# A change to a kernel

A Trainium2 kernel in raw Bass. Each change is traced through the code before it is run; then its result is given, and at the end why.

## The inputs

From the reference program:

~~~python
D_MODEL = 1024
BATCH = 1
SEQ = 256
DEPTH = 2
GRID_W = 64
CTX_LEN = 256
HEAD_DIM = 64
AXIS_DIM = HEAD_DIM // 2
ROPE_THETA = 10000.0
EPS = 1e-6
Q_BLOCK = 128
N_MOD = 6
GLA_HEADS = 4
GLA_DK = 64
GLA_DV = 128
GLA_GATE_RANK = 16
GLA_GATE_NORM = 16.0
GLA_CHUNK = 64
ATT_HEADS = 8
ATT_KV_HEADS = 2
SWA_HEADS = 16
SWA_KV_HEADS = 2
SWA_WINDOW = 128
MOE_GROUPS = 4
MOE_EXPERTS_PER_GROUP = 4
MOE_TOPK = 2
D_EXPERT = 256
EVEN_WIDTHS = (GLA_HEADS * GLA_DK, GLA_HEADS * GLA_DK, GLA_HEADS * GLA_DV, GLA_HEADS * GLA_DV,
               2 * GLA_GATE_RANK, ATT_HEADS * HEAD_DIM, ATT_KV_HEADS * HEAD_DIM, ATT_KV_HEADS * HEAD_DIM)
EVEN_IN = sum(EVEN_WIDTHS)
EVEN_MIX = GLA_HEADS * GLA_DV + ATT_HEADS * HEAD_DIM
ODD_Q = SWA_HEADS * HEAD_DIM
ODD_KV = SWA_KV_HEADS * HEAD_DIM
ODD_IN = ODD_Q + 2 * ODD_KV
ODD_MIX = ODD_Q
N_EVEN = (DEPTH + 1) // 2
N_ODD = DEPTH // 2
DEPTH_2 = 4
N_MIXERS = 4
RMS_EPS = 1e-6
NEG_INF = -1e30
TINY = 1e-30
A_HEADS = D_MODEL // HEAD_DIM
def setup_inputs(seed=0):
    out = dict(first_inputs(seed))
    for name, value in second_inputs(seed + 1).items():
        if name != "x":
            out[name + "_2"] = value
    return out
def setup_inputs(seed=0):
    import zlib
    import numpy as np
    out = dict(_drawn_inputs(seed))
    spreads = {}
    factors = {'norm_mix': 2.797,
     'gla_gate_b': 2.914,
     'gla_out_norm': 5.802,
     'att_q_norm': 8.0,
     'att_k_norm': 8.0,
     'swa_sink': 8.0,
     'swa_q_norm': 8.0,
     'swa_k_norm': 8.0,
     'router_group_b': 55.698,
     'router_expert_b': 18.489,
     'a_cmp_pos_k_2': 14.43,
     'b_sub_gain_2': 29.808,
     'norm_ffn': 3.551,
     'norm_post_2': 4.157}
    for name, (base, spread) in spreads.items():
        noise = np.random.default_rng([zlib.crc32(name.encode()), seed]).standard_normal(out[name].shape)
        drawn = base * np.exp(spread * noise) if base else spread * noise
        out[name] = jnp.asarray(drawn.astype(out[name].dtype))
    for name, factor in factors.items():
        out[name] = (out[name] * factor).astype(out[name].dtype)
    return out
~~~

## The kernel

This version passes the check below. Parts that the changes do not touch are left out, as marked.

~~~python
from contextlib import ExitStack
import numpy as np
import concourse.bass as bass
from concourse import mybir
F32 = mybir.dt.float32
F32R = mybir.dt.float32r
U32 = mybir.dt.uint32
ACT = mybir.ActivationFunctionType
ALU = mybir.AluOpType
AX = mybir.AxisListType
P = 128
S = 256
# ... lines 13 to 16 left out
LT = S // P
# ... lines 18 to 113 left out
    before = (p[:, None] < p[None, :]).astype(np.float32)
# ... lines 115 to 210 left out
class Banks:
    def __init__(self, banks, full, free):
        self.banks, self.full, self.free = banks, full, free
        self.fills = self.drains = 0
    def take(self, pe):
        n = self.fills
        if n >= len(self.banks):
            pe.wait_ge(self.free, n - len(self.banks) + 1)
        self.fills += 1
        return self.banks[n % len(self.banks)]
    def drained(self, pe, fills=None):
        fills = self.fills if fills is None else fills
        if fills:
            pe.wait_ge(self.free, fills)
# ... lines 225 to 231 left out
    def next(self, semaphore, n=1):
        self.count[semaphore.name] = self.count.get(semaphore.name, 0) + n
        self.eng.wait_ge(semaphore, self.count[semaphore.name])
# ... lines 235 to 237 left out
def build_program(nc, d_x, d_ctx, d_w, d_small, d_post, d_const, d_late, d_dilated, d_out, layers=6):
    with ExitStack() as stack:
        def sb(name, *shape):
            return stack.enter_context(nc.sbuf_tensor(name, [P, *shape], F32))
        def sem(name):
            return stack.enter_context(nc.semaphore(name))
        def shared(dtype):
            return [nc.sbuf_tensor(f"{name}_{dtype.name}", [P, *shape], dtype)
                    for name, shape in (("x", (NT, D)), ("ring", (SLOTS, HALF)), ("hT", (KT * 2 * S,)),
                                        ("Z", (NT * 2336,)), ("mix", (NT, D)), ("arena", (8200,)))]
        bank = [stack.enter_context(nc.psum_tensor(f"bank{i}", [P, 512], F32)) for i in range(8)]
        with ExitStack() as zone:
            x, ring, hT_flat, Z, mix, arena = (zone.enter_context(t) for t in shared(F32))
# ... lines 251 to 260 left out
        dense = stack.enter_context(nc.sbuf_tensor("dense", [P, 512], mybir.dt.bfloat16))
# ... lines 262 to 273 left out
        split_at = {"first": (arena_r[:, 0:KT * 2 * S], arena_r[:, KT * 2 * S:2 * KT * 2 * S]),
                    "experts": (Z_r[:, 0:KT * 2 * S], Z_r[:, KT * 2 * S:2 * KT * 2 * S]),
                    "project": (x_r[:, LT:NT, :].rearrange("p t n -> p (t n)"), mix_r[:, LT:NT, :].rearrange("p t n -> p (t n)")),
# ... lines 277 to 330 left out
        x_ready = sem("x_ready")
        heads_ready = sem("heads_ready")
        mix_ready = sem("mix_ready")
# ... lines 334 to 363 left out
        rows_sent = sem("rows_sent")
# ... lines 365 to 374 left out
        A = Banks(bank[0:4], a_full, a_free)
        SC = Banks(bank[4:6], s_full, s_free)
        V = Banks(bank[6:8], v_full, v_free)
        PT = Banks(bank[0:2], pt_full, pt_free)
        SQ = Banks(bank[2:6], q_full, probs_ready)
        E = Banks(bank[4:6], e_full, e_free)
        ST = Banks(bank[4:6] + bank[0:4], t_full, stick_probs)
# ... lines 382 to 386 left out
        G = Banks(bank[0:4], pairs_full, pairs_free)
# ... lines 388 to 402 left out
        mod_bank, mod_turn_bank = bank[4], bank[5]
        mod_rows_early = scratch[:, 0:512].rearrange("p (j n) -> p j n", j=4)
        mod_rows_late = mix[:, 0:NT, 768:896]
# ... lines 406 to 433 left out
        tile_y = [mix[:, b, :] for b in range(3)]
        gathered = Z[:, 0:2 * NT * D].rearrange("p (t h n) -> p t h n", t=NT, h=2)
        kdup = Z[:, LT * 3632:LT * 3632 + 2048]
        cdup = mix[:, 2:4, :]
# ... lines 438 to 446 left out
        cmp_rows = mix[:, 2:4, :]
# ... lines 448 to 495 left out
        def _(act):
# ... lines 497 to 504 left out
            def mod_copy(rows, n=1):
                for _ in range(min(n, MOD_STEPS - mod_copies[0])):
# ... lines 507 to 543 left out
            def normed(t):
                seen.next(scale_ready)
                nc.scalar.activation(mix[:, t, :], x[:, t, :], ACT.Copy, scale=rstd[:, t:t + 1]).then_inc(normed_ready, 1)
# ... lines 547 to 577 left out
            def block_out(dst, scale):
# ... lines 579 to 581 left out
                nc.scalar.activation(dst, bank[4 + t][:, :], ACT.Copy, scale=scale).then_inc(block_free, 1)
            def projected(blocks, first=None, scale=lambda t: 1.0, after=None, between=None, by_tiles=False):
                n_chunks = sum(w // 256 for _, _, w in blocks)
# ... lines 585 to 638 left out
            def sparse_experts():
                def x_high(j):
                    for h in range(2):
                        act.wait_ge(xt_full, 2 * j + h + 1)
                        nc.scalar.activation(xT_high[j % 2][:, h * 512:(h + 1) * 512], bank[2 + h][:, :], ACT.Copy).then_inc(xt_high, 1)
                def hidden_high(j):
                    act.wait_ge(ht_full, j + 1)
                    nc.scalar.activation(hidT_high[j % 2], bank[6][:, 0:FE], ACT.Copy).then_inc(ht_high, 1)
                def y_out(j):
# ... lines 648 to 650 left out
                    nc.scalar.activation(tile_y[j % 3][:, 0:512], bank[4][:, :], ACT.Copy).then_inc(y_made, 1)
                    act.wait_ge(tile_used, CHUNK_OF["down", j] + 1)
                    nc.scalar.activation(tile_y[j % 3][:, 512:D], bank[5][:, :], ACT.Copy).then_inc(y_made, 1)
                x_high(0)
                for j in range(TILES + 1):
# ... lines 656 to 663 left out
                    if j < TILES:
                        act.wait_ge(tile_used, CHUNK_OF["up1", j] + 1)
                        silu(tile_silu[j % 2], bank[j % 2][:, 0:FE]).then_inc(silu_made, 1)
# ... lines 667 to 675 left out
            def experts(i):
# ... lines 677 to 679 left out
                def silu_gate(e, parity, first):
                    for f in range(2):
# ... lines 682 to 684 left out
                        silu(silu_g[parity][:, f, 0:N], bank[f][:, 0:N]).then_inc(g_free, 1)
# ... lines 686 to 711 left out
            def route_exps(i):
                log_exp()
                for _ in range(2):
                    seen.next(route_in)
                    src = route_buf[i][_]
# ... lines 717 to 720 left out
            def first_layer(i):
                T = NT if i == 0 else LT
                for t in range(NT):
                    if i == 0:
                        act.wait_ge(x_loaded, 32)
                    else:
                        seen.next(x_ready)
# ... lines 728 to 757 left out
                def after(n, t):
# ... lines 759 to 761 left out
                    if n == 1 and t > 0:
                        seen.next(x_ready)
# ... lines 764 to 767 left out
                seen.next(x_ready)
# ... lines 769 to 818 left out
            def attention_heads(i):
                if i == 0:
# ... lines 821 to 823 left out
                    for s in range(2):
                        keys = 512 if s == 0 else 256
                        n_u = LT * 8
                        for u in range(n_u + 2):
# ... lines 828 to 830 left out
                            if u < n_u:
                                seen.next(max_ready)
                                exp_probs(u, bank[2 + u % 4][:, 0:keys], p_ring[u % 3][:, 0:keys], s * 16 + u).then_inc(probs_ready, 1)
# ... lines 834 to 837 left out
                else:
# ... lines 839 to 842 left out
                    for u in range(n_u + 2):
# ... lines 844 to 846 left out
                        if u < n_u:
                            seen.next(max_ready)
                            exp_probs(u, bank[2 + u % 4][:, :], p_ring[u % 3][:, 0:512], u, scale=head_rstd[:, root_of(u):root_of(u) + 1])
# ... lines 850 to 854 left out
            def second_layer(i):
# ... lines 856 to 859 left out
                for t in range(LT):
                    seen.next(x_ready)
# ... lines 862 to 968 left out
            def differential():
# ... lines 970 to 972 left out
                def head_sums(g):
                    act.wait_ge(head_values, g + 1)
                    for n in range(4):
                        at = slice(g % 2 * 512 + n * 2 * HD, g % 2 * 512 + (n + 1) * 2 * HD)
                        m = nc.scalar.activation(weighed[:, n * 2 * HD:(n + 1) * 2 * HD], mix[:, g // 2, at], ACT.Square,
# ... lines 978 to 1031 left out
        def _(pe):
# ... lines 1033 to 1046 left out
                nc.tensor.matmul(out, left[0], right[0], start=start, stop=False)
                nc.tensor.matmul(out, left[0], right[1], start=False, stop=False)
                return nc.tensor.matmul(out, left[1], right[0], start=False, stop=stop)
            half_count = [0]
            def chunk_done(ins, n=-1):
                half_count[0] += 1
                ins.then_inc(chunk_used, 1)
                tenancy[n][1:] = [chunk_used, half_count[0]]
            def chunk_done_with(pool):
                tenancy[-1][1:] = [pool.full, pool.fills]
            mod_steps = [0]
            def mod_turn(rows):
                n = mod_steps[0] - 1
                pe.wait_ge(mod_copied, n + 1)
                for j in range(4):
                    m = n * 4 + j
                    i = nc.tensor.matmul(mod_turn_bank[:, 2 * m:2 * m + 2], rows[:, j, :], cn("pick"), start=True, stop=True)
                return i
            def mod_half(rows, kh):
                w = chunk().rearrange("p (k n) -> p k n", k=4)
                if kh == 0 and mod_steps[0] not in (0, MOD_EARLY):
                    mod_turn(rows)
                for k in range(4):
                    i = nc.tensor.matmul(mod_bank[32 * k:32 * k + 2, :], cond[:, 4 * kh + k, :], w[:, k, :],
                                         start=(kh == 0), stop=(kh == 1), tile_position=(0, 32 * k))
                if kh == 0:
                    chunk_done(i)
                    return
                mod_steps[0] += 1
                i.then_inc(mod_full, 1)
                tenancy[-1][1:] = [mod_full, mod_steps[0]]
            def mod_step(rows):
                for kh in range(2):
                    mod_half(rows, kh)
            def mod_early():
                pe.wait_ge(mod_cleared, 1)
                for _ in range(MOD_EARLY):
                    mod_step(mod_rows_early)
                mod_turn(mod_rows_early).then_inc(mod_turned, 1)
            def mod_late(n):
                for _ in range(min(n, MOD_STEPS - mod_steps[0])):
                    mod_step(mod_rows_late)
            def transposes(src, T):
                per = 4 // T
                for j in range(KT // per):
                    b = A.take(pe)
                    for n in range(per):
                        for t in range(T):
# ... lines 1095 to 1109 stand in the diff
                    pe.wait_ge(block_free, block_fills[0])
                SC.drained(pe)
                E.drained(pe)
                def products(w, c, t):
                    pe.wait_ge(act_low, low0 + 2 * t + c + 1)
                    for k in range(4):
# ... lines 1116 to 1121 stand in the diff
                    second()
                w1 = split_chunk(4)
# ... lines 1124 to 1129 stand in the diff
                tenancy[-1][1:] = [block_full, block_fills[0]]
                seen.count["act_low"] = low0 + 4
            def project(name, T, blocks, between=None, after_chunk=None, begun=0):
                hT = split_views(name, T)
                low0 = seen.count.get("act_low", 0)
                for n, (tiles, w) in enumerate(blocks, begun):
                    banks = [A.take(pe) for _ in range(tiles)]
                    rows_per = KT // (w // 256)
                    for k0 in range(0, KT, rows_per):
                        last = k0 + rows_per == KT
                        high, low = split_chunk(rows_per)
                        for t in range(tiles):
                            for k in range(rows_per):
                                ready = low0 + (k0 + k) * T // 4 + 1
                                if n == 0 and t == 0 and ready > seen.count.get("act_low", 0):
                                    seen.next(act_low)
                                i = split_product(banks[t][:, 0:w], [v[:, k0 + k, t * P:(t + 1) * P] for v in hT],
                                                  (high[:, k, :], low[:, k, :]), k0 + k == 0, k0 + k == KT - 1)
                            if last:
                                i.then_inc(a_full, 1)
                        if last:
                            chunk_done_with(A)
                        else:
                            chunk_done(i)
                        if after_chunk:
                            after_chunk(n, k0 // rows_per)
                    if between:
                        between(n)
            def project_narrow(T, w, N):
                hT = hT4 if T == 4 else hT2
                group = 32 if N <= 32 else 64
                n_groups = P // group
                b = A.take(pe)
                for k in range(KT):
                    at = group * (k % n_groups)
                    i = nc.tensor.matmul(b[at:at + N, 0:T * P], w[:, k, :], hT[:, k, :], start=(k < n_groups),
                                         stop=(k >= KT - n_groups), tile_position=(0, at))
                i.then_inc(a_full, 1)
            def fold(bank, T, name, N):
                for t in range(T):
                    i = nc.tensor.matmul(bank[:, t * N:(t + 1) * N], scratch[:, t * P:(t + 1) * P], late(name)[:, 0:N], start=True, stop=True)
                return i
            def early_rows(i, T, u):
                if early_row(T, u) is None:
                    return
                what, s, h = early_row(T, u)
                b = PT.take(pe)
                for j in range(4):
# ... lines 1178 to 1181 left out
            def gate_row_products(i, T, which):
                for s in range(T // LT):
                    for h in range(2):
                        b = A.take(pe)
# ... lines 1186 to 1190 left out
            def head_features(src, n_ft, T):
                per = 4 // T
                for j in range(n_ft // per):
                    b = A.take(pe)
# ... lines 1195 to 1198 left out
            def attend(n_u, score, turn, weigh, lag_events, lead=2, between=None, paired=False, turned=A, filler=DENSE, last=None):
                pT_at = {}
                for step in range(n_u + lead + 1):
# ... lines 1202 to 1207 left out
                    if lead <= step < n_u + lead:
                        u = step - lead
                        seen.next(lag_events)
                        b = turned.take(pe)
                        for _ in range(DENSE_PAIRED if paired else filler):
                            nc.tensor.matmul(b[:, :], dense[:, 0:P], dense[:, :], start=True, stop=True)
                        turn(u, b).then_inc(turned.full, 1)
                        pT_at[u] = turned.fills
                    if last and step == n_u + lead:
                        last()
                    if step > lead:
                        turned.drained(pe, pT_at[step - lead - 1])
# ... lines 1220 to 1224 left out
            def gla():
# ... lines 1226 to 1228 left out
                A.drained(pe)
                seen.next(mod_ready)
                gw = sm("gate_w", "p (d n) -> p d n", d=2)
                for d in range(2):
                    if d == 1:
                        mod_late(MOD_GATES)
                    for f in range(2):
                        b = V.take(pe)
                        nc.tensor.matmul(b[:, :], gw[:, d, f * P:(f + 1) * P], lrT, start=True,
                                         stop=True).then_inc(v_full, 1)
                def pair_products(blocks):
                    banks = [G.take(pe) for _ in range(2)]
# ... lines 1241 to 1269 left out
                G.drained(pe)
                seen.next(level_ready)
                xi = X[len(LEVELS) % 2].rearrange("p (w f t) -> p w f t", w=4, f=2)
                for d in range(2):
                    b = A.take(pe)
# ... lines 1275 to 1279 left out
                A.drained(pe)
                for d in range(2):
                    b = A.take(pe)
# ... lines 1283 to 1287 left out
                A.drained(pe)
                V.drained(pe)
                for s in range(2):
                    for j in range(2):
                        b = V.take(pe)
# ... lines 1293 to 1306 left out
            def first_attention(i):
                if i == 0:
# ... lines 1309 to 1311 left out
                    head_features(lambda t, f: mix[:, t, 512 + f * P:512 + (f + 1) * P], 2, NT)
                    A.drained(pe)
                    q4 = aq.rearrange("p (f t) -> p f t", f=4)
                    k4 = ak[:, 0:1024].rearrange("p (v t) -> p v t", v=2)
                    for s in range(2):
                        keys = 512 if s == 0 else 256
                        k0 = 0 if s == 0 else S
                        def score(u):
                            banks = [SQ.take(pe) for _ in range(2)]
# ... lines 1321 to 1324 left out
                        def weigh(u):
                            h = u % 8
                            if h == 0:
                                out_bank[0] = V.take(pe)
# ... lines 1329 to 1337 left out
                else:
                    z = zs[1]
                    seen.next(heads_ready)
                    head_features(lambda t, f: mix[:, t, f * P:(f + 1) * P], 2, NT)
# ... lines 1342 to 1344 left out
                    A.drained(pe)
                    q8 = aq.rearrange("p (f t) -> p f t", f=8)
                    k4 = ak[:, 0:1024].rearrange("p (v t) -> p v t", v=2)
                    def score(u):
                        banks = [SQ.take(pe) for _ in range(2)]
# ... lines 1350 to 1353 left out
                    def weigh(u):
                        h = u % 16
                        if h % 8 == 0:
                            out_bank[0] = V.take(pe)
# ... lines 1358 to 1366 left out
            def router(i, T):
                project_narrow(T, sm("router_w", "p (l k n) -> p l k n", l=2, k=KT)[:, i], 20)
                pe.wait_ge(late_loaded, 16)
                A.drained(pe)
                fold(V.take(pe), T, "fold32", 20).then_inc(v_full, 1)
            def ranks(T):
                pe.wait_ge(earlier_ready, 1)
                pe.wait_ge(picks_ready, 1)
                b = V.take(pe)
                nc.tensor.matmul(b[:, 0:NE * T], earlier[:, :], picks[:, :], start=True, stop=False, skip_group_check=True)
                for d in range(1, T):
                    nc.tensor.matmul(b[:, NE * d:NE * T], dense[:, 0:P], picks[:, 0:NE * (T - d)], start=False, stop=(d == T - 1),
                                     skip_group_check=True)
                for t in range(T):
                    m = nc.tensor.matmul(b[:, NE * T:NE * (T + 1)], dense[:, 0:P], picks[:, NE * t:NE * (t + 1)], start=(t == 0),
                                         stop=(t == T - 1), skip_group_check=True)
                m.then_inc(v_full, 1)
            def sparse_experts():
                A.drained(pe)
                SC.drained(pe)
                V.drained(pe)
                low0 = 2 * splits[0]
                moe_at[0] = len(tenancy)
                def parts(c, k):
                    pe.wait_ge(low_ready, low0 + 2 * (c + 1))
                    return [v.rearrange("p (k n) -> p k n", k=k) for v in (tile_high(c), tile_low(c))]
                def turn_x(j):
                    pe.wait_ge(sent_loaded[j % 2], 16 * (j // 2 + 1))
                    for h in range(2):
                        if j:
                            pe.wait_ge(xt_low, 2 * (j - 1) + h + 1)
                        for n in range(4):
                            m = nc.tensor.transpose(bank[2 + h][:, n * P:(n + 1) * P],
                                                    sent_x[j % 2][:, (4 * h + n) * P:(4 * h + n + 1) * P], ident)
                        m.then_inc(xt_full, 1)
                def gate_up(j, kh):
                    w = parts(CHUNK_OF["up0" if kh == 0 else "up1", j], 4)
                    if kh == 0 and j >= 2:
                        pe.wait_ge(hid_made, j - 1)
                    pe.wait_ge(xt_low, 2 * j + kh + 1)
                    for k in range(4):
                        at = slice((4 * kh + k) * P, (4 * kh + k + 1) * P)
                        m = split_product(bank[j % 2][:, :], (xT_high[j % 2][:, at], xT_low[j % 2][:, at]),
                                          [v[:, k, :] for v in w], kh == 0 and k == 0, kh == 1 and k == 3)
                    m.then_inc(tile_used, 1)
                def turn_hidden(j):
                    pe.wait_ge(hid_made, j + 1)
                    if j:
                        pe.wait_ge(ht_low, j)
                    for f in range(2):
                        m = nc.tensor.transpose(bank[6][:, f * P:(f + 1) * P], tile_hid[j % 2][:, f * P:(f + 1) * P], ident)
                    m.then_inc(ht_full, 1)
                def down(j):
                    w = parts(CHUNK_OF["down", j], 2)
                    pe.wait_ge(ht_low, j + 1)
                    for h in range(2):
                        if j:
                            pe.wait_ge(y_made, 2 * (j - 1) + h + 1)
                        for f in range(2):
                            at = slice(f * P, (f + 1) * P)
# ... lines 1427 to 1432 stand in the diff
                        gate_up(j, 0)
                    if j + 1 < TILES:
                        turn_x(j + 1)
                    if j:
                        turn_hidden(j - 1)
                    if j < TILES:
                        gate_up(j, 1)
                    if j:
                        down(j - 1)
                splits[0] += len(TILE_ORDER)
                for c in RING_CHUNKS:
                    tenancy.append([len(tenancy) % SLOTS, tile_used, c + 1])
                pe.wait_ge(y_made, 2 * TILES)
                pe.wait_ge(xt_low, 2 * TILES)
                pe.wait_ge(ht_low, TILES)
                pe.wait_ge(hid_made, TILES)
            def experts(i):
                T = NT if i == 0 else LT
                N = T * P
                hT = hT4 if T == 4 else hT2
                base = 0
                d_base = 0
                A.drained(pe)
                SC.drained(pe)
                V.drained(pe)
                half0 = half_count[0]
                first, low0 = len(tenancy), 2 * splits[0]
                moe_at[i] = (first, half0, d_base)
                xT = split_views("experts", T)
                low_seen = seen.count["act_low"]
                def slot(c):
                    return (first + c) % SLOTS
                def parts(c, low, k):
                    pe.wait_ge(low_ready, low)
                    return [v[:, slot(c), :].rearrange("p (k n) -> p k n", k=k) for v in (ring_high, ring_low)]
                def gate_up(e, c, low, start, start_of_layer=False):
                    for kh in range(2):
                        w = parts(c + kh, low(c + kh), 4)
                        for f in range(4):
                            if kh == 0 and not start:
                                pe.wait_ge(g_free if f < 2 else u_free, e * 2 + (f % 2 - 1))
                            for k in range(4):
                                if start_of_layer and f == 0 and low_seen + (4 * kh + k) * T // 4 + 1 > seen.count["act_low"]:
                                    seen.next(act_low)
                                m = split_product(bank[f][:, 0:N], [v[:, k, f * P:(f + 1) * P] for v in w],
                                                  [v[:, 4 * kh + k, :] for v in xT], kh == 0 and k == 0, kh == 1 and k == 3)
                            if kh == 1:
                                m.then_inc(g_full if f < 2 else u_full, 1)
                        if kh == 0:
                            m.then_inc(chunk_used, 1)
                def down(e, n, parity, c, low, start):
# ... lines 1484 to 1486 left out
                    for t in range(T):
                        for h in range(2):
# ... lines 1489 to 1491 left out
                            for f in range(2):
                                m = split_product(bank[4 + b % 4][:, :], [v[:, f, t * P:(t + 1) * P] for v in hidden_rows],
# ... lines 1494 to 1502 left out
                    def low_j(c):
                        return j * 12 + (low(c) - 12)
                    gate_up(j * 2 + base, 5, low_j, False)
                    down(j * 2 + (base - 1), j * (2 * per) + (d_base - per), 1, 7, low_j, False)
                    gate_up(j * 2 + (base + 1), 8, low_j, False)
                    down(j * 2 + base, j * (2 * per) + d_base, 0, 10, low_j, False)
                down(base + NE - 1, d_base + (NE - 1) * per, 1, 3 * NE - 1, low, False)
                splits[0] += 3 * NE
                half_count[0] += NE
                for q in range(3 * NE):
                    tenancy.append([slot(q), d_full, d_base + NE * per])
                pe.wait_ge(g_free, 2 * (base + NE))
                pe.wait_ge(u_free, 2 * (base + NE))
                pe.wait_ge(d_free, d_base + NE * per)
            def first_layer(i):
                T = NT if i == 0 else LT
                if i == 0:
                    mod_early()
                seen.next(normed_ready, NT)
                transposes(mix, NT)
                if i == 0:
                    project("first", NT, [(NT, 512)] * 4 + [(NT, 256)],
                            after_chunk=lambda n, kh: mod_half(mod_rows_late, kh) if n < MOD_BETWEEN else None)
                    pe.wait_ge(small_loaded, 32)
                    project_narrow(NT, sm("lr_w", "p (k n) -> p k n", k=KT), 32)
                    A.drained(pe)
                    gla()
                else:
                    project("first", NT, [(NT, 256)] + [(LT, 512)] * 2)
                    A.drained(pe)
                if i == 0:
                    seen.next(mod_ready)
                first_attention(i)
                V.drained(pe)
                transposes(mix, T)
                project("first", T, [(T, 512)] * 2)
                seen.next(normed_ready, T)
                transposes(mix, T)
                A.drained(pe)
                router(i, T)
                gate_row_products(i, T, 5)
                if i == 0:
                    ranks(T)
                    sparse_experts()
                else:
                    experts(i)
            heads_turned = [0]
            def turn_first():
                turn_tile(mix, 0, lambda h: pe.wait_ge(mix_first, len(mixed)) if h == 0 else None)
# ... lines 1552 to 1560 stand in the diff
                        n_ft = 6 if i == 4 else 8
                        for at in (0,) if i == 2 else (0, n_ft * P):
                            head_features(lambda t, f: zs[i][:, t, at + f * P:at + (f + 1) * P], n_ft, LT)
                        heads_turned[0] = A.fills
                project("project", LT, [(LT, 512)] * (IN_BLOCKS[i] - 1), between, begun=1)
                pe.wait_ge(block_free, block_fills[0])
                if i == 2:
                    project_narrow(LT, sm("gl_w", "p (k n) -> p k n", k=KT), 48)
                    A.drained(pe)
                    fold(A.take(pe), LT, "fold64", 48).then_inc(a_full, 1)
                    A.drained(pe)
                else:
                    A.drained(pe, heads_turned[0])
                name = "project_sparse" if i == 2 else "project"
                mixed.append(i)
# ... lines 1576 to 1584 stand in the diff
                seen.next(heads_ready)
                kd = kdup.rearrange("p (t f n) -> p t f n", t=LT, f=8)
                head_features(lambda t, f: kd[:, t, f, :], 8, LT)
                cd = cdup
                head_features(lambda t, f: cd[:, t, f * P:(f + 1) * P], 8, LT)
                for src in range(2):
                    b = V.take(pe)
                    seen.next(cmp_blk)
                    for c in range(2):
                        w = chunk().rearrange("p (l n) -> p l n", l=8)
                        for l in range(8):
                            i = nc.tensor.matmul(b[0:60, 0:256], blk[src][:, c * 8 + l, :], w[:, l, :],
                                                 start=(c == 0 and l == 0), stop=(c == 1 and l == 7))
                        if c == 0:
                            chunk_done(i)
                    i.then_inc(v_full, 1)
                    chunk_done_with(V)
                w2k = sm("w2_k", "p (k n) -> p k n", k=2)
                w2v = sm("w2_v", "p (k n) -> p k n", k=2)
                q8 = aq.rearrange("p (f t) -> p f t", f=8)
                fills = {}
                def compressed(u):
                    if u == CMP_TURN:
                        for src in range(2):
                            seen.next(cmp_hid)
                            for kt in range(2):
                                b = A.take(pe)
                                nc.tensor.transpose(b[:, 0:60], hidden[0:60, src * 256 + kt * P:src * 256 + (kt + 1) * P],
                                                    ident[0:60, 0:60]).then_inc(a_full, 1)
                        fills["hidden"] = A.fills
                    if u == CMP_KV:
                        A.drained(pe, fills["hidden"])
                        b = A.take(pe)
                        for kt in range(2):
                            i = nc.tensor.matmul(b[:, 0:60], w2k[:, kt, :], hidT_k[:, kt, :], start=(kt == 0), stop=(kt == 1))
                        i.then_inc(a_full, 1)
                        b = A.take(pe)
                        for hk in range(4):
                            for kt in range(2):
                                i = nc.tensor.matmul(b[:, hk * 64:(hk + 1) * 64], hidT_v[:, kt, hk].rearrange("p g n -> p (g n)"),
                                                     w2v[:, kt, :], start=(kt == 0), stop=(kt == 1))
                        i.then_inc(a_full, 1)
                        fills["kv"] = A.fills
                    if u in CMP_SCORE:
                        qt = CMP_SCORE.index(u)
                        A.drained(pe, fills["kv"])
                        banks = [SC.take(pe) for _ in range(2)]
                        for h in range(16):
                            i = nc.tensor.matmul(banks[h % 2][:, (h // 2) * CMP_N:(h // 2 + 1) * CMP_N],
# ... lines 1634 to 1637 left out
                    if u in CMP_PROBS:
                        seen.next(cmp_probs)
                        b = A.take(pe)
# ... lines 1641 to 1643 left out
                        fills["probs"] = A.fills
                    if u in CMP_OUT:
                        A.drained(pe, fills["probs"])
                        for half in range(2):
                            b = A.take(pe)
# ... lines 1649 to 1654 left out
                def score(u):
                    qt = u // 16
                    nk = P * (qt + 1)
                    banks = [SC.take(pe) for _ in range(2)]
# ... lines 1659 to 1665 left out
                def weigh(u):
                    h, qt = u % 16, u // 16
                    if h % 4 == 0:
                        out_bank[0] = V.take(pe)
# ... lines 1670 to 1679 left out
            def differential():
# ... lines 1681 to 1683 left out
                def score(u):
                    h, qt = u % 8, u // 8
                    nk = P * (qt + 1)
                    for m in range(2):
                        b = E.take(pe)
                        nc.tensor.matmul(b[:, 0:nk], q8[rows_of(m), h, qt * P:(qt + 1) * P],
                                         k8[rows_of(m), h, 0:nk], start=True, stop=True).then_inc(e_full, 1)
                def weigh(u):
                    h, qt = u % 8, u // 8
                    if h % 4 == 0:
                        out_bank[0] = V.take(pe)
# ... lines 1695 to 1700 left out
            def dilated_heads():
# ... lines 1702 to 1704 left out
                def score(u):
                    h, qt = u % 4, u // 4
                    nk = P * (qt + 1)
                    for part in ((0, 1), (2,)):
                        b = E.take(pe)
# ... lines 1710 to 1714 left out
                def weigh(u):
                    h, qt = u % 4, u // 4
                    if h % 2 == 0:
                        out_bank[0] = V.take(pe)
# ... lines 1719 to 1732 left out
            def stick():
# ... lines 1734 to 1736 left out
                def score(s):
                    banks = [ST.take(pe) for _ in range(2)]
# ... lines 1739 to 1752 left out
                def weigh(s):
                    if s % 4 == 0:
                        out_bank[:] = [V.take(pe) for _ in range(LT)]
# ... lines 1756 to 1769 left out
                for s in range(10):
                    if s == 1:
                        A.drained(pe)
# ... lines 1773 to 1788 left out
        def _(dve):
# ... lines 1790 to 1798 left out
            def vbank():
                return V.filled_bank(dve)
# ... lines 1801 to 1807 left out
            def chunk_low(n, ready=None, halves=(0, 1)):
                slot = n % SLOTS
                if ready is None:
                    if 0 in halves:
                        splits[0] += 1
                    ready = 2 * splits[0]
                for h in halves:
                    half = slice(h * HALF // 2, (h + 1) * HALF // 2)
                    dve.wait_ge(high_ready, ready + (h - 1))
# ... lines 1817 to 1840 left out
            def rows_low(t, name="project"):
# ... lines 1842 to 1882 left out
            def heads_first(t):
# ... lines 1884 to 1889 left out
                if t < LT:
                    rotate(z[:, t, 1536:2176], 10, t, mix[:, :, 0:512])
                n = twice(mix[:, t, 512:768], z[:, t, 2048:2176], 2)
                if t == NT - 1:
                    signal(n, heads_ready)
            def heads_second(first):
# ... lines 1896 to 1907 left out
                for t in range(NT):
# ... lines 1909 to 1913 left out
                    n = twice(mix[:, t, 0:256], k, 2)
# ... lines 1915 to 1931 left out
            def gla():
# ... lines 1933 to 2030 left out
                for t in range(NT):
                    b = vbank()
                    then(ve.tensor_copy(mix[:, t, 0:512], b[:, :]), v_free)
                    head_squares(mix[:, t, 0:512], 4, GLA_DV, 4 * t, t == NT - 1)
            def gla_output(t):
# ... lines 2036 to 2038 left out
                scale_heads(mix[:, t, 0:512], 4, GLA_DV, 4 * t)
                gain_heads(mix[:, t, 0:512], 4, sm("gla_norm"))
                then(ve.tensor_tensor(mix[:, t, 0:512], mix[:, t, 0:512], zs[0][:, t, 1024:1536], ALU.mult))
            def attention_first():
                for s in range(2):
                    keys = 512 if s == 0 else 256
                    def out(u):
# ... lines 2046 to 2049 left out
                        signal(ve.tensor_tensor(mix[:, 2 * s + qt, 512:1024].rearrange("p (h d) -> p h d", h=8),
# ... lines 2051 to 2065 left out
            def attention_second():
                dve.wait_ge(late_loaded, 16)
                then(ve.tensor_scalar(neg_sink, sm("sink"), -1.0, None, ALU.mult))
                def out(u):
# ... lines 2070 to 2074 left out
                    signal(ve.tensor_tensor(mix[:, at // 16, c:c + 512].rearrange("p (h d) -> p h d", h=8),
# ... lines 2076 to 2091 left out
            def residual_mix(i, T):
                for n in range(2):
                    half = slice(n * 512, (n + 1) * 512)
                    for t in range(T):
# ... lines 2096 to 2099 left out
                        if n == 1:
                            signal(m, x_ready)
                    if n == 0:
                        chunk_low(STREAM[f"experts{i}"][0])
                dve.wait_ge(x_ready, own["x_ready"])
            def routing(i, T):
# ... lines 2106 to 2120 left out
                g_max, taken, total, g_weight, e_max = (buf(T) for _ in range(5))
                is_max, chosen, prob, rank, weight = (buf(T, 4) for _ in range(5))
# ... lines 2123 to 2168 left out
            def tokens(T):
                for t in range(T):
                    dve.wait_ge(normed_ready, NT + t + 1)
                    then(ve.tensor_tensor(token_rows[:, t, :], mix[:, t, :], scale_rows[:, t // LT, :], ALU.mult))
# ... lines 2173 to 2220 left out
            def sparse_experts(T):
                def x_low(j):
                    for h in range(2):
                        half = slice(h * 512, (h + 1) * 512)
                        dve.wait_ge(xt_high, 2 * j + h + 1)
                        ve.tensor_tensor(xT_low[j % 2][:, half], bank[2 + h][:, :], xT_high[j % 2][:, half],
                                         ALU.subtract).then_inc(xt_low, 1)
                def hidden_low(j):
                    dve.wait_ge(ht_high, j + 1)
                    ve.tensor_tensor(hidT_low[j % 2], bank[6][:, 0:FE], hidT_high[j % 2], ALU.subtract).then_inc(ht_low, 1)
                x_low(0)
                for j in range(TILES + 1):
# ... lines 2233 to 2240 left out
                    if j < TILES:
                        dve.wait_ge(silu_made, j + 1)
                        ve.tensor_tensor(tile_hid[j % 2], tile_silu[j % 2], bank[j % 2][:, FE:2 * FE], ALU.mult).then_inc(hid_made, 1)
# ... lines 2244 to 2247 left out
                for t in range(T):
                    first, second = gathered[:, t, 0, :], gathered[:, t, 1, :]
                    dve.wait_ge(y_weighed, t + 1)
                    then(ve.scalar_tensor_tensor(second, second, tile_weight[:, T + t:T + t + 1], first, ALU.mult, ALU.add))
                    then(ve.tensor_tensor(second, second, gate_rows[:, t // LT, :], ALU.mult))
                    signal(ve.tensor_tensor(x[:, t, :], x[:, t, :], second, ALU.add), x_ready)
                dve.wait_ge(x_ready, own["x_ready"])
            def experts(i, route_parts):
# ... lines 2256 to 2260 left out
                def gate(e, parity):
                    for f in range(2):
                        dve.wait_ge(g_free, e * 2 + (f + 1))
                        dve.wait_ge(u_full, e * 2 + (f + 1))
                        ve.tensor_tensor(hid[parity][:, f, 0:N], silu_g[parity][:, f, 0:N], bank[2 + f][:, 0:N],
# ... lines 2266 to 2273 left out
                def add(e, n, first):
                    for c in range(2 * T):
                        t, half = down_half(c)
                        dst = mix[:, t, half]
                        w = comb_flat[:, e * 4 + t:e * 4 + t + 1] if isinstance(e, int) else comb_flat[:, bass.ds(e * 4 + t, 1)]
                        dve.wait_ge(d_full, n + (c + 1))
                        src = bank[4 + c % 4][:, :]
# ... lines 2281 to 2285 left out
                def add_last(n):
                    for c in range(2 * T):
# ... lines 2288 to 2291 left out
                        ve.scalar_tensor_tensor(mix[:, t, half], bank[4 + c % 4][:, :], w, gate_rows[:, t // LT, half],
                                                ALU.mult, ALU.mult).then_inc(d_free, 1)
                        dve.wait_ge(d_free, n + (c + 1))
                        m = ve.tensor_tensor(x[:, t, half], x[:, t, half], mix[:, t, half], ALU.add)
                        if c % 2:
                            signal(m, x_ready)
# ... lines 2298 to 2329 left out
                dve.wait_ge(x_ready, own["x_ready"])
            def first_layer(i):
# ... lines 2332 to 2351 left out
                if i == 0:
                    tokens(T)
                    chunks_low(STREAM["experts0"][0] + 1, SLOTS - 1)
                    for _ in routing(0, T):
# ... lines 2356 to 2363 left out
            def second_layer(i):
# ... lines 2365 to 2380 left out
                rows_low(1, "project_sparse" if i == 2 else "project")
                chunks_low(STREAM[f"out{i}"][0] + SLOTS, 4 - SLOTS)
                dve.wait_ge(post_loaded, 16 * (i - 1))
                y = mix[:, 0:LT, :]
                for n in range(2):
                    half = slice(n * 512, (n + 1) * 512)
                    for t in range(LT):
                        dve.wait_ge(a_free if n else block_free, whole["y", i, n, t])
                        m = signal(ve.tensor_tensor(y[:, t, half], zo[LT][:, t, half], post_row[:, half], ALU.mult), dve_step)
                        if n == 1:
                            inv_root()
                            dve.wait_ge(dve_step, m)
                            signal(ve.scalar_tensor_tensor(x[:, t, :], y[:, t, :], rstd[:, t:t + 1], x[:, t, :], ALU.mult, ALU.add), x_ready)
                    if n == 0 and i + 1 < layers:
                        chunk_low(STREAM[f"in{i + 1}"][0])
                dve.wait_ge(x_ready, own["x_ready"])
            def gate(i, t, c, width, done):
                at = slice(c, c + width)
                z = zs[i][:, t, GATE_AT[i] + c:GATE_AT[i] + c + width]
                signal(ve.tensor_tensor(mix[:, t, at], mix[:, t, at], z, ALU.mult), done)
# ... lines 2401 to 2413 left out
            def sparse():
# ... lines 2415 to 2484 left out
                def out(u):
# ... lines 2486 to 2494 left out
                    dst = mix[:, qt, h0 * HD:(h0 + 4) * HD].rearrange("p (h d) -> p h d", h=4)
# ... lines 2496 to 2503 left out
                    gate(2, qt, h0 * HD, 4 * HD, mix_ready if h0 in (4, 12) else dve_step)
                n_u = LT * 16
                for u in range(n_u + 5):
# ... lines 2507 to 2510 left out
                    if u == 16 + 5:
                        dve.wait_ge(a_free, whole["cmp", 0])
                        then(ve.tensor_tensor(mix[:, 0, :], mix[:, 0, :], cmp_rows[:, 0, :], ALU.add))
# ... lines 2514 to 2520 left out
            def differential():
# ... lines 2522 to 2538 left out
                def group(g):
                    return mix[:, g // 2, g % 2 * 512:g % 2 * 512 + 512]
# ... lines 2541 to 2547 left out
                def normed(g):
# ... lines 2549 to 2554 left out
                    signal(m, mix_ready if g // 2 == LT - 1 else mix_first if g == 1 else dve_step)
# ... lines 2556 to 2569 left out
            def dilated_heads():
# ... lines 2571 to 2589 left out
                for u in range(n_u + 5):
# ... lines 2591 to 2593 left out
                    if u >= 5 and (u - 5) % 2 == 1:
# ... lines 2595 to 2598 left out
                        then(ve.tensor_tensor(mix[:, v // 4, c:c + 512].rearrange("p (h d) -> p h d", h=2),
# ... lines 2600 to 2602 left out
                        gate(4, v // 4, c, 512, mix_ready if v // 4 == LT - 1 else mix_first if v == 3 else dve_step)
                    if u == n_u + 3:
                        rows_low(0)
            def stick():
# ... lines 2607 to 2610 left out
                def out(half):
# ... lines 2612 to 2614 left out
                    for t in range(LT):
                        b = vbank()
                        z = zs[5][:, t, GATE_AT[5] + 512 * half:GATE_AT[5] + 512 * (half + 1)]
                        signal(ve.tensor_tensor(mix[:, t, at], b[:, :], z, ALU.mult), v_free)
                for s in range(10):
                    if 1 <= s < 9:
                        finish(s - 1)
                    if s < 8:
                        soft = stick_sum[s % 2]
                        banks = [ST.filled_bank(dve) for _ in range(2)]
# ... lines 2625 to 2647 left out
        def _(pool):
# ... lines 2649 to 2651 left out
            nc.gpsimd.memset(dense[:, :], 1.0).then_inc(dense_ready, 1)
# ... lines 2653 to 2667 left out
            def add_sums(i):
                T = NT if i == 0 else LT
                pool.wait_ge(a_free, whole["gates2", i])
                for c in range(2 * T):
                    t, half = down_half(c)
                    pool.wait_ge(d_free, (NE - 2) * 2 * T + c + 1)
                    nc.gpsimd.tensor_tensor(mix[:, t, half], mix[:, t, half], gate_rows[:, t // LT, half], ALU.mult).then_inc(sum_gated, 1)
                    seen.next(sum_gated)
                    nc.gpsimd.tensor_tensor(x[:, t, half], x[:, t, half], mix[:, t, half], ALU.add).then_inc(sum_added, 1)
            def spread_tokens(T):
# ... lines 2678 to 2680 left out
                for t in range(T):
                    for h in range(2):
                        nc.gpsimd.indirect_dma_start(sent, bass.IndirectOffsetOnAxis(ap=idx[:, h * T + t:h * T + t + 1], axis=0),
                                                     token_rows[:, t, :], None).then_inc(rows_sent, 16)
# ... lines 2685 to 2695 left out
            def load_post(i, x_tiles):
                if x_tiles:
                    pool.wait_ge(x_ready, x_tiles)
# ... lines 2699 to 2706 left out
                nc.gpsimd.tensor_copy(earlier[:, :], late("before")).then_inc(earlier_ready, 1)
# ... lines 2708 to 2737 left out
        def _(sp):
# ... lines 2739 to 2758 left out
            def tile_loads():
# ... lines 2760 to 2781 left out
                sp.wait_ge(rows_sent, 16 * 2 * NT)
# ... lines 2783 to 2841 left out
            sp.wait_ge(x_ready, {1: 8, 2: 12}.get(layers, 12 + 2 * (layers - 2)))
# ... lines 2843 to 2857 left out
~~~

## The check

Each version is built for the chip and then run in the instruction-level simulator with its race detector on. The run must end, and the outputs must be finite and agree with the reference within bounds. A version can fail by a data race, a semaphore race, a deadlock, NaN or inf, wrong values, a read of memory that it has not written, or a refusal by the build. The simulator fills memory that was never written with NaN and refuses most reads of bytes that still belong to an earlier tile.

## Change 1, to the kernel above

~~~diff
--- before.py
+++ after.py
@@ -1095,15 +1095,20 @@
                             i = nc.tensor.transpose(b[:, (n * T + t) * P:(n * T + t + 1) * P],
                                                     src[:, t, (j * per + n) * P:(j * per + n + 1) * P], ident)
                     i.then_inc(a_full, 1)
-            def turn_tile(src, t, ready):
+            def keep_active(b, n):
+                for _ in range(n):
+                    nc.tensor.matmul(b[:, :], dense[:, 0:P], dense[:, :], start=True, stop=True)
+            def turn_tile(src, t, ready, constant=0):
                 for h in range(2):
+                    b = A.take(pe)
+                    if h == 0:
+                        keep_active(b, constant)
                     ready(h)
-                    b = A.take(pe)
                     for n in range(4):
                         i = nc.tensor.transpose(b[:, n * P:(n + 1) * P], src[:, t, (4 * h + n) * P:(4 * h + n + 1) * P], ident)
                     i.then_inc(a_full, 1)
             block_fills = [0]
-            def first_block(name, second, early):
+            def first_block(name, second, early, constant, constant_second):
                 hT = split_views(name, LT)
                 low0 = seen.count.get("act_low", 0)
                 if block_fills[0]:
@@ -1116,6 +1121,7 @@
                         m = split_product(bank[4 + t][:, :], [v[:, 4 * c + k, t * P:(t + 1) * P] for v in hT],
                                           [v[:, k, :] for v in w], c == 0 and k == 0, c == 1 and k == 3)
                     return m
+                keep_active(bank[4], constant)
                 w0 = split_chunk(4)
                 products(w0, 0, 0)
                 if early:
@@ -1124,6 +1130,7 @@
                 products(w1, 1, 0).then_inc(block_full, 1)
                 if not early:
                     second()
+                keep_active(bank[5], constant_second)
                 chunk_done(products(w0, 0, 1), -2)
                 products(w1, 1, 1).then_inc(block_full, 1)
                 block_fills[0] += LT
@@ -1427,6 +1434,10 @@
                             m = split_product(bank[4 + h][:, :], (hidT_high[j % 2][:, at], hidT_low[j % 2][:, at]),
                                               [v[:, f, h * 512:(h + 1) * 512] for v in w], f == 0, f == 1)
                         m.then_inc(half_made if h == 0 else tile_used, 1)
+                for n in range(4):
+                    pe.wait_ge(rows_sent, 16 * (n + 5))
+                    keep_active(bank[2], 4)
+                keep_active(bank[2], 6)
                 turn_x(0)
                 for j in range(TILES + 1):
                     if j < TILES:
@@ -1552,9 +1563,10 @@
             mixed = []
             def second_layer(i):
                 def turn_x(t):
-                    turn_tile(x, t, lambda h: pe.wait_ge(x_ready, 12 + LT * (i - 2) - 1 + t) if h == 0 else None)
+                    turn_tile(x, t, lambda h: pe.wait_ge(x_ready, 12 + LT * (i - 2) - 1 + t) if h == 0 else None,
+                              6 if t == 0 else 0)
                 turn_x(0)
-                first_block("project", lambda: turn_x(1), True)
+                first_block("project", lambda: turn_x(1), True, 10, 0)
                 def between(n):
                     if n == HEADS_AFTER[i]:
                         A.drained(pe, A.fills - LT)
@@ -1576,9 +1588,9 @@
                 {2: sparse, 3: differential, 4: dilated_heads, 5: stick}[i]()
                 if i == 5:
                     turn_tile(mix, 0, lambda h: V.drained(pe, V.fills - 3 + 2 * h))
-                    first_block(name, lambda: turn_tile(mix, 1, lambda h: V.drained(pe, V.fills - 2 + 2 * h)), True)
+                    first_block(name, lambda: turn_tile(mix, 1, lambda h: V.drained(pe, V.fills - 2 + 2 * h)), True, 6, 0)
                 else:
-                    first_block(name, lambda: turn_tile(mix, 1, lambda h: seen.next(mix_ready)), False)
+                    first_block(name, lambda: turn_tile(mix, 1, lambda h: seen.next(mix_ready), 4), False, 4, 4)
                 project(name, LT, [(LT, 512)], begun=1)
             def sparse():
                 z = zs[2]
~~~

### Trace

1. The diff, hunk by hunk.
 - `keep_active(b, n)`: n matmuls of `dense` by `dense` into a bank, without increments.
 - `turn_tile`: `A.take(pe)` moves ahead of `ready(h)`; at h == 0, `constant` filler matmuls go into the taken bank.
 - `first_block`: filler into `bank[4]` before the first product and into `bank[5]` before tile 1.
 - `sparse_experts`: four PE waits on `rows_sent` (80, 96, 112, 128), four fillers after each, then six, all into `bank[2]`.
 - `second_layer`: counts 6 and 10 in front.
 - The tail of a layer: 6 and 0 for layer 5, otherwise 4, 4 and 4.

2. Is the filler operand legal and written? `dense` is a bf16 `[P, 512]` tensor, filled by `nc.gpsimd.memset(dense[:, :], 1.0).then_inc(dense_ready, 1)`. Each filler has K=128, M=128 and 512 output columns, one 2 KiB fp32 bank. The same operands serve in `attend`, and `ranks` uses `dense[:, 0:P]`, all in layers before or at the new places. With `start=True` each filler overwrites. SBUF does not grow.

3. Does a filler's value survive into a result? In `turn_tile` the eight transposes over two banks cover 4 × 128 = 512 columns per bank, and these transposes do not accumulate. In `first_block` the first product carries `c == 0 and k == 0` as its start flag over the whole bank, and the filler stands ahead of it. The Trainium skill's PSUM page says that a first matmul clears the bits of its bank and overwrites. For `bank[5]`, filler comes before `products(w0, 0, 1)`, while the open group of tile 0 is in `bank[4]` and already closed by `products(w1, 1, 0)`. No sum is disturbed.

4. Can the moved `A.take` deadlock or overwrite a bank in use? `take` waits for `a_free >= n - 4 + 1`, meaning the drain of the bank's preceding fill. For n = 0 to 3 no wait is needed. For n = 10 the wait is 7, which is the drain of fill 6 in the same bank. That drain belongs to earlier work and does not depend on the transposes that follow. `ready` adds only waits, and no PE instruction with an increment stands between the two, so swapping two waits cannot form a cycle.

5. Does another pool still own banks 0 to 3 when filler enters an A bank? In layer 2, `turn_x(0)` follows `experts(1)`, whose end has `pe.wait_ge(g_free, ...)`, `pe.wait_ge(u_free, ...)` and `d_free`, for full counts. In layers 2 to 4 the heads use SC or E (banks 4 and 5), V (6 and 7) and A. For layer 5, ST includes `bank[0:4]`, but its tail calls `turn_tile` with constant 0, so transposes still stand after `V.drained`. The entry of layer 5 precedes ST. This suspicion closes.

6. Is `bank[4]` free before the early filler, which no longer stands behind `act_low`? `first_block` first waits for `block_free` at `block_fills[0]`, then `SC.drained(pe)` and `E.drained(pe)`. In layer 2 the earlier `experts` users are covered by the `d_free` wait. In layer 5's tail the last users are ST's: 8 scores × 2 = 16 fills over six banks, so fills 12 and 13, of score 6, were the last in banks 4 and 5. V then has 4 fills; `turn_tile(mix, 0, ...)` waits V at 1 and at 3, and the third fill comes from the second half of `weigh`, which consumes score 6's probabilities. Their production follows the reads of those banks. `bank[5]` has the same waits. Closed, as far as the printed lines show.

7. Is `bank[2]` free in `sparse_experts`? The function begins with `A.drained(pe)`, `SC.drained(pe)` and `V.drained(pe)`. Bank 2 is an A bank, and SQ's older use was followed by A fills in `transposes` and `project`. The next writer is `turn_x(0)`, on PE, and matmuls complete in order. Its reader on ACT waits for `xt_full >= 1`, raised by the transposes. No bank conflict arises.

8. Can the four waits on `rows_sent` be reached? The pool runs `for t in range(T): for h in range(2):` with T = 4, thus 8 scatters × 16 = 128. The last wait is 16 × (3 + 5) = 128, the total that `sp.wait_ge(rows_sent, 16 * 2 * NT)` already asks for. The scatter needs ranks, and PE issued `ranks(T)` before `sparse_experts`. No cycle is visible.

9. Are the partial values well defined? The first wait is 80, after five of eight scatters; the next are 96 and 112. The printed loop issues each `indirect_dma_start(...).then_inc(rows_sent, 16)` straight after the last, with no wait on `rows_sent` between trips. All eight may thus be in flight on one semaphore. The Trainium skill's DMA page says that each of up to 16 engines posts its own +1 independently, and that when two DMAs share a semaphore a wait for an earlier multiple can pass on the later one's early completions. So 80 can be met by 5 whole scatters, or by 4 whole ones and parts of scatters 5, 6 and 7. Different increments can meet the same wait.

10. Does a line close that? The gates before the loop and after it stand in lines left out, but the three loop lines are whole. The only printed older waiter asks for 128, where every increment is in and no ambiguity remains. `turn_x` reads `sent_x` only after `sent_loaded`, and the fillers read only `dense`, so the ambiguous waits damage no value. The waits themselves remain ambiguous at 80, 96 and 112.

11. Weighing: the filler writes and the moved `take` close on `a_free`, `block_free` and the drains. The single open finding is the partial waits on a semaphore shared by eight unordered scatters; it exists on every schedule and in layer 0, before any later change matters. Values would come out right, so a failure would be a reported semaphore race. The remaining doubt is whether scatters on one Pool queue count as ordered for that check, on which the skill's text leans to no.

Verdict before the run: it fails with a semaphore race (chance of passing: 36 in 100).

### Result

The version failed with a semaphore race.

~~~text
SemaphoreRace: PE (I-4831) waits for semaphore $192 rows_sent >= 80, which can be met by Pool (I-14812) (incremented it to 16), Pool (I-14815) (incremented it to 32), Pool (I-14818) (incremented it to 48), Pool (I-14821) (incremented it to 64), Pool (I-14824) (incremented it to 80) and also by Pool (I-14821) (incremented it to 64), Pool (I-14824) (incremented it to 80), Pool (I-14827) (incremented it to 96), Pool (I-14830) (incremented it to 112), Pool (I-14833) (incremented it to 128): on hardware the wait may pass after either.
~~~

## Trying a fix

Step 9 found it: the PE wait on `rows_sent` for 80 is met by the five Pool increments to 80, or by the one to 64 and those to 128. The waits for 96 and 112 share the slip. A repair needs a count that admits only one set: 128.

~~~diff
--- before.py
+++ after.py
@@ -1435,7 +1435,6 @@
                                               [v[:, f, h * 512:(h + 1) * 512] for v in w], f == 0, f == 1)
                         m.then_inc(half_made if h == 0 else tile_used, 1)
-                for n in range(4):
-                    pe.wait_ge(rows_sent, 16 * (n + 5))
-                    keep_active(bank[2], 4)
+                pe.wait_ge(rows_sent, 16 * 2 * NT)
+                keep_active(bank[2], 16)
                 keep_active(bank[2], 6)
                 turn_x(0)
~~~

Eight scatters add 16 each, so 128 needs every increment, as in the printed wait of `sp`. All 22 fillers stay ahead of `turn_x(0)`, in a drained bank, but the pacing between scatters goes. No semaphore or space is added. The remaining risk is a second fault that the first one hid, in the early fillers of `bank[4]` and `bank[5]` or the moved `A.take`; the printed drains cover these, so passing is likely. Chance of passing: 83 in 100.

The patched version passed the check.

The pass confirms that the full count of 128 is reached and leaves no ambiguous wait; the patched version was not run on a chip. The patch cures the race. It gives up the four fillers after each partial count: all 22 now follow the last scatter. "A repair needs a count" is too narrow, since one semaphore per scatter would also be unambiguous. The other hunks passed together with it.

## Why change 1 failed

The rule is the checker's reading of a wait for at least a count on a semaphore that several DMAs in flight increment: an increment that the wait does not count must be ordered after the wait, or after the increments that it does count. The scatters left over at a partial count are ordered after neither. Before the change, the printed waiter on `rows_sent` was that of `sp`, for the full total, which leaves no increment over.

On a chip the wait can pass early, as the message says, but only filler follows it: `keep_active` reads `dense` and writes `bank[2]`, and `turn_x` has its own wait on `sent_loaded`. From the code, only the timing of filler would change (not run).

The trace in hindsight. Step 9 decided it, and step 10 rightly left the full count unambiguous and found no value at risk. Step 6 is loose in one count: `V.fills` runs on from the earlier layers in the printed `Banks`, so V does not stand at 4 and the waits are not at 1 and 3; they are for the first and third of layer 5's four V fills, and the conclusion of the step is unchanged. The doubt in step 11, whether scatters on one Pool queue count as ordered, is settled for the checker: it takes them as unordered. Steps 5, 6 and 8 lean in part on lines left out, such as the ends of the head loops and the producers of the scatter. The pass of the patched version agrees with steps 5 and 6, in the simulator only, and with step 8: PE waits there for the full count before `turn_x(0)`, and no deadlock follows.

To carry over. When a change adds a wait on a semaphore that several DMAs in flight increment, compare its value with the full total: by the DMA page a smaller value does not tell which DMA has landed. A smaller value is sound only where each increment left over is ordered after the wait, or after the increments that it counts.
